# A change to a kernel

A Trainium2 kernel in raw Bass. Each change is traced through the code before it is run; then its result is given, and at the end why.

## The inputs

From the reference program:

~~~python
D_MODEL = 1024
BATCH = 1
SEQ = 256
DEPTH = 1
CHUNK = 64
Q_BLOCK = 2 * CHUNK
HEAD_DIM = 64
CONV_CH = 256
CONV_W = 3
SB_HEADS = 6
FOX_HEADS = 6
SB_DIM = SB_HEADS * HEAD_DIM
FOX_DIM = FOX_HEADS * HEAD_DIM
D_MIX = CONV_CH + SB_DIM + FOX_DIM
D_IN = 3 * CONV_CH + 3 * SB_DIM + 3 * FOX_DIM + FOX_HEADS
N_MOD = 6
N_EXPERTS = 32
TOP_K = 4
D_EXPERT = D_MODEL
SWIGLU_ALPHA = 1.702
SWIGLU_LIMIT = 7.0
EPS = 1e-6
DEPTH_2 = 2
CTX_LEN = 256
GRID_W = 64
NA_HEADS = 6
NA_WIN_ROWS = 8
NA_WIN_COLS = 16
GLA_HEADS = 4
GLA_DK = 32
GLA_DV = 64
GLA_RANK = 16
GLA_GATE_NORM = 16.0
GLA_CHUNK = 64
GQA_Q_HEADS = 6
GQA_KV_HEADS = 2
GQA_REP = GQA_Q_HEADS // GQA_KV_HEADS
Q_BLOCK_2 = 128
ROPE_THETA = 10000.0
ROPE_AXIS_PAIRS = HEAD_DIM // 4
FFN_HIDDEN = ((8 * D_MODEL + 3 * 256 - 1) // (3 * 256)) * 256
NA_W = NA_HEADS * HEAD_DIM
GLA_KW = GLA_HEADS * GLA_DK
GLA_VW = GLA_HEADS * GLA_DV
GQA_QW = GQA_Q_HEADS * HEAD_DIM
GQA_KVW = GQA_KV_HEADS * HEAD_DIM
LN_EPS = 1e-5
def setup_inputs(seed=0):
    out = dict(first_inputs(seed))
    for name, value in second_inputs(seed + 1).items():
        if name != "x":
            out[name + "_2"] = value
    return out
def setup_inputs(seed=0):
    import zlib
    import numpy as np
    out = dict(_drawn_inputs(seed))
    spreads = {}
    factors = {'sb_q_g': 5.863,
     'sb_k_g': 6.691,
     'fox_q_g': 6.221,
     'fox_k_g': 4.97,
     'router_b': 3.468,
     'b_mlp1': 8.0,
     'b_mlp2': 8.0,
     'ctx_2': 4.228,
     'b_ada_2': 5.556,
     'na_rpb_2': 64.0,
     'gla_wa2_2': 6.472,
     'gla_ba_2': 45.082,
     'gla_norm_w_2': 8.0,
     'gqa_qnorm_w_2': 8.0,
     'gqa_knorm_w_2': 8.0}
    for name, (base, spread) in spreads.items():
        noise = np.random.default_rng([zlib.crc32(name.encode()), seed]).standard_normal(out[name].shape)
        drawn = base * np.exp(spread * noise) if base else spread * noise
        out[name] = jnp.asarray(drawn.astype(out[name].dtype))
    for name, factor in factors.items():
        out[name] = (out[name] * factor).astype(out[name].dtype)
    return out
~~~

## The kernel

This version passes the check below. Parts that the changes do not touch are left out, as marked.

~~~python
from contextlib import ExitStack, contextmanager
import numpy as np
import concourse.bass as bass
from concourse import mybir
F32 = mybir.dt.float32
F32R = mybir.dt.float32r
U32 = mybir.dt.uint32
I32 = mybir.dt.int32
ALU = mybir.AluOpType
ACT = mybir.ActivationFunctionType
AX_X = mybir.AxisListType.X
P = 128
D = 1024
KC = D // P
S = 256
HD = 64
HEADS = 6
CONV = 256
EXPERTS = 32
TOPK = 4
HIDDEN = 2816
FC = HIDDEN // P
# ... lines 23 to 29 stand in the diff
EPS_RMS = 1e-6
EPS_LN = 1e-5
ALPHA = (2.0 * LAYERS) ** 0.25
NEG = -1e30
SWIGLU_LIMIT = 7.0
SWIGLU_ALPHA = 1.702
PARTS = 2
PIECES = ((0, 6), (6, 11))
SLOTS = 4
CW = 256
# ... lines 40 to 47 left out
def shape_tables():
    i = np.arange(P)
    f = np.float32
    t = {
# ... lines 52 to 55 left out
        "halves": (i[:, None] // 64 == i[None, :] // 64).astype(f),
        "headmask": ((i[:, None] // GDK == np.arange(GH)[None, :]) * GDK ** -0.5).astype(f),
        "headdiag": (i[:, None] // GDK == np.arange(GH * GDV)[None, :] // GDV).astype(f),
# ... lines 59 to 65 stand in the diff
    strict = i[None, :] < i[:, None]
    t["causal"] = np.concatenate([z, np.where(causal, 0, NEG)], 1).astype(f)
    t["strictneg"] = np.concatenate([z, np.where(strict, 0, NEG)], 1).astype(f)
    t["strict01"] = np.concatenate([z + 1, strict], 1).astype(f)
    c, k = i % 64, np.arange(64)
    lo = np.clip(c - 8, 0, 48)
# ... lines 72 to 92 left out
    return np.concatenate(list(t.values()), axis=1)
def pack(parts):
    at, where = 0, {}
# ... lines 96 to 98 left out
    return np.ascontiguousarray(np.concatenate(list(parts.values()), axis=1)), where
def feature_columns(v):
    return np.asarray(v).reshape(-1, P).T
def row(v):
    return np.tile(np.asarray(v).reshape(1, -1), (P, 1))
def packed_vectors(a):
    v = {
        "c": feature_columns(a["c"][0]),
        "cc": np.stack([feature_columns(a["c_2"][0]), feature_columns(a["c_ctx_2"])], 2).reshape(P, -1),
        "norm1_g": feature_columns(a["norm1_g"][0]),
        "norm2_g": feature_columns(a["norm2_g"][0]),
# ... lines 110 to 117 stand in the diff
        "f_b": row(a["fox_f_b"][0]),
        "sb_q_g": row(a["sb_q_g"][0]), "sb_k_g": row(a["sb_k_g"][0]),
# ... lines 120 to 140 left out
        self.sem, self.base, self.count = sem, 0, 0
    def one(self):
        self.count += 1
        return 1
    def at(self, n):
        return self.base + n
class Builder:
    def __init__(self, nc, dram, where):
        self.nc, self.dram, self.where = nc, dram, where
        self.ctx = ExitStack()
        self.counters = []
        self.names = {}
    def sb(self, name, shape, dt=F32, ctx=None):
        self.names[name] = self.names.get(name, 0) + 1
        if self.names[name] > 1:
            name += f"_{self.names[name]}"
        return (ctx or self.ctx).enter_context(self.nc.sbuf_tensor(name, shape, dt))
    def counter(self, name):
        s = Counter(self.ctx.enter_context(self.nc.semaphore(name)))
        self.counters.append(s)
        return s
# ... lines 162 to 167 left out
    def vec(self, name):
        at, n = self.where[name]
        return self.vecs[:, at:at + n]
    def tab(self, name):
        at, n = self.twhere[name]
        return self.tables[:, at:at + n]
    def allocate(self):
        nc = self.nc
        self.bank = [self.ctx.enter_context(nc.psum_tensor(f"bank{i}", [P, 512], F32)) for i in range(8)]
        self.ring = self.sb("ring", [P, SLOTS, KC, CW])
        self.landed = [self.ctx.enter_context(nc.semaphore(f"landed{i}")) for i in range(SLOTS)]
# ... lines 179 to 186 left out
        self.pe_ready = self.counter("pe_ready")
        self.dve_ready = self.counter("dve_ready")
# ... lines 189 to 197 left out
        self.turned = self.counter("turned")
# ... lines 199 to 202 left out
        self.gate_ready = self.counter("gate_ready")
# ... lines 204 to 209 left out
        self.tables = self.sb("tables", [P, self.dram["tables"].shape[1]])
# ... lines 211 to 217 left out
    def plan_chunks(self):
        d, plan, shape = self.dram, [], []
        def add(a, k0, kn, c0, width):
            half = (kn + 1) // 2
# ... lines 222 to 234 left out
        self.n_moe = len(plan)
# ... lines 236 to 258 left out
        self.next_use = 0
    def refill(self, sp, chunks):
        end = min(self.next_issue + chunks, self.issue_end)
        for n in range(self.next_issue, end):
            if n >= SLOTS:
                counter, value = self.free_at[n - SLOTS]
                sp.wait_ge(counter.sem, value)
            for (kk, cc), src in self.plan[n]:
                sp.dma_start(self.ring[:, n % SLOTS, kk, cc], src).then_inc(self.landed[n % SLOTS], 16)
        self.next_issue = end
    def plan_use(self, groups, whole=()):
        v, split, first = self.sums_ready.count, self.lo_ready.count, self.next_use
# ... lines 271 to 284 left out
        first = self.next_use
# ... lines 286 to 289 left out
        return dict(first=first, x0=x0, chunks=x1 - x0, bias=bias, nv=nv)
# ... lines 291 to 297 left out
    def side_step(self, pe, side, step):
        x, quarter = step // 4, step % 4
        nv, n = side["nv"], side["first"] + x
        w, landed = self.slot(n)
        cond = self.cond if nv == 1 else self.cond_pair
        if quarter == 0:
# ... lines 304 to 306 left out
            pe.wait_ge(self.landed[n % SLOTS], landed)
# ... lines 308 to 312 left out
    def side_last(self, pe, side):
        pe.wait_ge(self.rows_taken.sem, self.rows_taken.at(side["chunks"]))
        self.side_turn(side, side["chunks"] - 1).then_inc(self.rows_turned.sem, self.rows_turned.one())
    def side_copy(self, eng, copy, side, x):
        eng.wait_ge(self.rows_summed.sem, self.rows_summed.at(x + 1))
# ... lines 318 to 320 left out
        nv, c0, c1 = side["nv"], 2 * side["x0"], 2 * (side["x0"] + side["chunks"])
# ... lines 322 to 329 left out
    def split_buffers(self, name, depth, ctx):
        return [self.sb(f"{name}_{part}", [P, depth, KC, CW], F32R, ctx=ctx) for part in ("whi", "wlo")]
# ... lines 332 to 334 left out
        src, landed = self.slot(first + x)
# ... lines 336 to 343 left out
        src, _ = self.slot(first + x)
# ... lines 345 to 364 left out
        nv, c, pair = 1, self.cond[:, :, :], self.cond_pair[:, :, :]
        src, src_pair = (self.vec(x).rearrange("p (k v) -> p k v", k=KC) for x in ("c", "cc"))
# ... lines 367 to 408 left out
            def _(sp):
                self.refill(sp, chunks)
    def rms_modulate(self, gain, shift, scale):
        nc = self.nc
        total = self.bank[0][:, 0:S]
# ... lines 414 to 433 left out
            def _(pe):
                for k in range(KC):
                    pe.wait_ge(self.dve_ready.sem, self.dve_ready.at(k + 1))
                    mm = nc.tensor.matmul(total, self.tab("ones")[:, 0:P], self.h[:, k, S:2 * S],
                                          start=(k == 0), stop=(k == KC - 1))
                mm.then_inc(self.pe_ready.sem, self.pe_ready.one())
# ... lines 440 to 466 left out
        chunks = len(layout)
# ... lines 468 to 530 left out
            def _(dve):
                for i in nth:
                    self.split_low(dve, bufs, n, i, nth[i])
                    if i == 0:
                        self.input_low(dve, x, width)
            @block.sync
            def _(sp):
                self.refill(sp, chunks)
# ... lines 539 to 548 left out
                        mm = nc.tensor.transpose(self.bank[g % 8][0:rows, P * b:P * b + P], src, self.tab("ident"))
                    mm.then_inc(self.pe_ready.sem, self.pe_ready.one())
            @block.scalar
            def _(act):
                for g in range(0, len(jobs), 2):
                    sources, rows, dst = jobs[g]
                    act.wait_ge(self.pe_ready.sem, self.pe_ready.at(g + 1))
                    nc.scalar.copy(dst, self.bank[g % 8][0:rows, 0:P * len(sources)])\
                        .then_inc(self.act_ready.sem, self.act_ready.one())
            @block.vector
            def _(dve):
                for g in range(1, len(jobs), 2):
                    sources, rows, dst = jobs[g]
                    dve.wait_ge(self.pe_ready.sem, self.pe_ready.at(g + 1))
                    nc.vector.tensor_copy(dst, self.bank[g % 8][0:rows, 0:P * len(sources)])\
                        .then_inc(self.dve_ready.sem, self.dve_ready.one())
    def attention(self, units, name, side=None):
        nc = self.nc
        count = len(units)
        ident = self.tab("ident")
# ... lines 569 to 616 left out
                def _(sp):
                    self.refill(sp, side["chunks"])
# ... lines 619 to 721 left out
            def _(act):
                for i in range(4):
                    self.split_high(act, bufs, n, i)
                    if i == 0:
                        self.input_high(act, x, width)
# ... lines 727 to 745 left out
            def _(sp):
                self.refill(sp, 4)
# ... lines 748 to 787 left out
    def conv_and_gates(self, tok, conv, vpad, ctx):
# ... lines 789 to 794 left out
        side = self.plan_side(SIDES1["conv"], "b_ada", 1)
# ... lines 796 to 799 left out
        with self.stage() as block:
# ... lines 801 to 824 left out
            def _(sp):
                self.refill(sp, side["chunks"])
# ... lines 827 to 863 left out
            def _(dve):
# ... lines 865 to 873 left out
                for t in range(2):
                    for kind in range(2):
# ... lines 876 to 879 left out
                        nc.vector.reduce_sum(ms[:, t, kind, :], v, AX_X).then_inc(step.sem, step.one())
# ... lines 881 to 893 left out
                for t in range(2):
                    for kind in range(2):
# ... lines 896 to 900 left out
                        for q in range(2):
                            g = self.vec(("sb_" if kind == 0 else "fox_") + ("q_g" if q == 0 else "k_g"))
                            dst = v[:, 6 * q:6 * q + 6, :] if kind == 0 else fox[:, t, 6 * q:6 * q + 6, 0:HD]
# ... lines 904 to 937 left out
            def _(pe):
                for c in range(4):
                    pe.wait_ge(self.dve_ready.sem, self.dve_ready.at(c + 1))
                    nc.tensor.matmul(self.bank[c][:, :], self.tab("halves"),
                                                       sq[:, 2 * c:2 * c + 2, :], start=True, stop=True)\
                                                           .then_inc(self.pe_ready.sem, self.pe_ready.one())
# ... lines 944 to 952 left out
    def experts(self):
        with ExitStack() as ctx:
            comb = self.sb("moe_comb", [P, 2, EXPERTS], ctx=ctx)
            comb_t = self.sb("moe_comb_t", [EXPERTS, S], ctx=ctx)
# ... lines 957 to 965 stand in the diff
            self.mixture(comb_t, b2, ctx)
    def route(self, comb, comb_t, b2, ctx):
# ... lines 968 to 978 left out
        place_t = self.sb("rt_place_t", [EXPERTS, S], ctx=ctx)
        n_own = self.sb("rt_n_own", [EXPERTS, 1], ctx=ctx)
        after = self.sb("rt_after", [EXPERTS, 1], ctx=ctx)
# ... lines 982 to 993 stand in the diff
        side = self.plan_side((0, FRONT2), "b_ada0", 2)
        with self.stage() as block:
            @block.sync
            def _(sp):
                self.load(sp, b2[:, :], self.dram["b_mlp2"][0])
                self.refill(sp, side["chunks"])
                sp.wait_ge(self.loaded, self.n_loaded)
            @block.tensor
            def _(pe):
# ... lines 1003 to 1007 left out
                for x, (t, half) in enumerate(pieces):
# ... lines 1009 to 1011 left out
                    mm.then_inc(self.turned.sem, self.turned.one())
# ... lines 1013 to 1017 left out
                    mm = nc.tensor.transpose(self.bank[1][0:EXPERTS, P * t:P * t + P], comb[:, t, :], self.tab("ident"))
# ... lines 1019 to 1032 left out
                for t in range(2):
                    c = slice(P * t, P * t + P)
                    nc.tensor.matmul(tables[:, 0, t, 0:ITEMW], place_t[:, c], owns[:, :], start=True, stop=False)
# ... lines 1036 to 1061 stand in the diff
                        .then_inc(step.sem, step.one())
                dve.wait_ge(step.sem, step.count)
# ... lines 1064 to 1095 left out
                nc.vector.tensor_copy(comb_t[:, :], self.bank[1][0:EXPERTS, 0:S]).then_inc(step.sem, step.one())
                dve.wait_ge(self.pe_ready.sem, self.pe_ready.at(3))
                nc.vector.tensor_scalar(n_own[:, :], among[:, S - 1:S], 0.5, None, ALU.is_gt).then_inc(step.sem, step.one())
# ... lines 1099 to 1107 left out
                nc.vector.tensor_tensor(begin[:, :], ends, n_own[:, :], ALU.subtract).then_inc(step.sem, step.one())
                dve.wait_ge(step.sem, step.count)
                nc.vector.tensor_scalar(owns[:, :], items, begin[:, :], None, ALU.is_ge).then_inc(step.sem, step.one())
# ... lines 1111 to 1116 left out
                nc.vector.tensor_tensor(less[:, :], less[:, :], owns[:, :], ALU.mult)\
                    .then_inc(self.dve_ready.sem, self.dve_ready.one())
# ... lines 1119 to 1133 stand in the diff
                for x, (t, half) in enumerate(pieces):
                    act.wait_ge(self.turned.sem, self.turned.at(x + 1))
                    nc.scalar.copy(self.turned_h[:, t, 512 * half:512 * half + 512], self.bank[4 + x][:, :])\
# ... lines 1137 to 1141 left out
                e.then_inc(self.act_ready.sem, self.act_ready.one())
                for x in range(side["chunks"]):
# ... lines 1144 to 1353 stand in the diff
            def _(dve):
                for d in range(KC):
                    nc.vector.scalar_tensor_tensor(self.res[:, d, 0:S], acc(d), self.mod[:, 5, d, 0:1],
                                                   self.res[:, d, 0:S], ALU.mult, ALU.add)
            @block.sync
            def _(sp):
                self.refill(sp, SLOTS)
# ... lines 1361 to 1376 left out
    def layer_norm(self, width, gain, bias, l):
        nc = self.nc
        total, spread = self.bank[0][:, 0:width], self.bank[1][:, 0:width]
# ... lines 1380 to 1385 left out
                    mm = nc.tensor.matmul(total, self.tab("ones")[:, 0:P], self.res[:, k, 0:width],
                                          start=(k == 0), stop=(k == KC - 1))
# ... lines 1388 to 1390 left out
                    mm = nc.tensor.matmul(spread, self.tab("ones")[:, 0:P], self.h[:, k, 0:width],
                                          start=(k == 0), stop=(k == KC - 1))
# ... lines 1393 to 1425 left out
    def feed_forward(self, width, vectors):
        nc = self.nc
        fp = FC // PARTS
        with ExitStack() as ctx:
            hid = [self.sb(f"ff_hid_{part}", [P, fp, width], F32R, ctx=ctx) for part in ("hi", "lo")]
            sig = self.sb("ff_sig", [P, 2, width], ctx=ctx)
# ... lines 1432 to 1434 left out
            total = PARTS * (fp + outs)
            lows, highs = self.lo_ready.count, self.hi_ready.count
            n = self.plan_use([1] * total)
            for part in range(PARTS):
                at = part * (fp + outs)
                with self.stage() as block:
                    @block.tensor
                    def _(pe):
                        for f in range(fp):
# ... lines 1444 to 1446 left out
                            for side in range(2):
                                hi, lo = (b[:, (at + f) % 2, :, P * side:P * side + P] for b in bufs)
# ... lines 1449 to 1457 left out
                    def _(act):
# ... lines 1459 to 1461 left out
                        for f in range(fp):
# ... lines 1463 to 1466 left out
                            nc.scalar.activation(sig[:, f % 2, :], self.bank[2 * (f % 4)][:, 0:width], ACT.Sigmoid)\
                                .then_inc(self.gate_ready.sem, self.gate_ready.one())
                    @block.vector
                    def _(dve):
# ... lines 1471 to 1476 left out
                        for f in range(fp):
                            self.split_low(dve, bufs, n, at + f + 1, highs + at + f + 2 - self.hi_ready.base)
                            s = sig[:, f % 2, :]
                            dve.wait_ge(self.gate_ready.sem, self.gate_ready.at(f + 1))
# ... lines 1481 to 1486 left out
                            nc.vector.tensor_copy(hid[0][:, f, :], s).then_inc(step.sem, step.one())
# ... lines 1488 to 1491 left out
                    def _(sp):
                        self.refill(sp, fp)
# ... lines 1494 to 1509 left out
                    def _(act):
                        for m in range(at + 1, min(at + outs + 1, total)):
                            self.split_high(act, bufs, n, m)
# ... lines 1513 to 1526 left out
                    def _(sp):
                        self.refill(sp, outs)
# ... lines 1529 to 1532 left out
            def _(sp):
                self.load(sp, bias[:, :, :, :], self.dram["na_bias"][l])
                sp.wait_ge(self.loaded, self.n_loaded)
            @block.vector
            def _(dve):
                dve.wait_ge(self.loaded, self.n_loaded)
                mask = self.tab("colneg").unsqueeze(1).to_broadcast([P, HEADS * 4, 64])
                for t in range(2):
                    v = bias[:, t, :, :].rearrange("p h (r c) -> p (h r) c", c=64)
                    nc.vector.tensor_tensor(v, v, mask, ALU.add)
    def linear_and_norms(self, tok, vz, tiles, asking, l):
        nc = self.nc
        side = self.plan_side(SIDES[l]["norms"], f"b_ada{l}", 2)
# ... lines 1546 to 1561 left out
            def _(pe):
                for step in range(4 * side["chunks"]):
                    self.side_step(pe, side, step)
                self.side_last(pe, side)
            @block.sync
            def _(sp):
                self.refill(sp, side["chunks"])
# ... lines 1569 to 1655 left out
                def _(pool):
                    nc.gpsimd.memset(wa[:, :, :], 0.0).then_inc(self.pool_ready.sem, self.pool_ready.one())
                    nc.gpsimd.memset(cum[:, :, :, 0:1], 0.0).then_inc(self.pool_ready.sem, self.pool_ready.one())
                    pool.wait_ge(self.pool_ready.sem, self.pool_ready.at(2))
                @block.tensor
                def _(pe):
                    pe.wait_ge(self.loaded, self.n_loaded)
                    for e in range(2):
                        mm = nc.tensor.matmul(self.bank[e][:, :], wa[:, e, :], lr, start=True, stop=True)
                    mm.then_inc(self.pe_ready.sem, self.pe_ready.one())
# ... lines 1666 to 1696 left out
                            nc.vector.tensor_tensor_scan(cum[:, e, s, 1:S + 1], self.tab("ones"),
                                                                  gate[:, e, S * s:S * s + S], 0.0, ALU.mult, ALU.add)\
# ... lines 1699 to 1703 left out
                    def _(sp):
                        self.refill(sp, side["chunks"])
# ... lines 1706 to 1758 left out
        side = self.plan_side(SIDES[l][f"stream{s}"], f"b_ada{l}", 2)
# ... lines 1760 to 1869 left out
                def _(sp):
                    self.refill(sp, side["chunks"])
# ... lines 1872 to 1982 left out
            def _(sp):
                self.load(sp, self.dram["out"], self.res[:, :, 0:S])
                sp.wait_ge(self.loaded, self.n_loaded)
# ... lines 1986 to 2016 left out
~~~

## The check

Each version is built for the chip and then run in the instruction-level simulator with its race detector on. The run must end, and the outputs must be finite and agree with the reference within bounds. A version can fail by a data race, a semaphore race, a deadlock, NaN or inf, wrong values, a read of memory that it has not written, or a refusal by the build. The simulator fills memory that was never written with NaN and refuses most reads of bytes that still belong to an earlier tile.

## Change 1, to the kernel above

~~~diff
--- before.py
+++ after.py
@@ -23,7 +23,8 @@
 LAYERS = 2
 GH, GDK, GDV = 4, 32, 64
 KV_HEADS = 2
-PLACES = P
+PLACES = 64
+PAIR = 2 * PLACES
 ITEMS = EXPERTS + TOPK * S // PLACES
 ITEMW = ITEMS + ITEMS % 2 + 2
 LEVELS = (128, 64, 32, 16, 8, 4, 2, 1)
@@ -59,7 +60,8 @@
         "iota": np.tile(np.arange(ITEMW, dtype=f), (P, 1)),
         "places": np.tile(np.arange(1, PLACES + 1, dtype=f), (P, 1)),
         "line": i.astype(f)[:, None],
-        "line1": (i + 1).astype(f)[:, None],
+        "line4": np.tile(4 * i.astype(f)[:, None], (1, P)),
+        "quarter": np.repeat((i[:, None] - np.arange(4)[None, :]).astype(f), PLACES, axis=1),
     }
     z = np.zeros((P, P), f)
     causal = i[None, :] <= i[:, None]
@@ -110,8 +112,7 @@
         "out_norm_g": feature_columns(a["out_norm_g"][0]),
         "b_ada": feature_columns(a["b_ada"][0]),
         "conv_w": a["conv_w"][0].reshape(3, 2, P).transpose(2, 1, 0).reshape(P, 6),
-        "b_glu": a["b_mlp1"][0][:, ::2].reshape(EXPERTS * KC, P).T,
-        "b_lin": a["b_mlp1"][0][:, 1::2].reshape(EXPERTS * KC, P).T,
+        "b_mlp1": a["b_mlp1"][0].reshape(4 * EXPERTS, 512),
         "router_b": row(a["router_b"][0]),
         "router_w": a["router_w"][0].reshape(KC, P, EXPERTS).transpose(1, 0, 2).reshape(P, -1),
         "w_f": a["w_in"][0][:, 3072:3078].reshape(KC, P, 6).transpose(1, 0, 2).reshape(P, -1),
@@ -957,9 +958,9 @@
             b2 = self.sb("moe_b2", [EXPERTS, D], ctx=ctx)
             self.item_place = self.sb("moe_item_place", [P, 2, ITEMW], ctx=ctx)
             self.item_gate = self.sb("moe_item_gate", [P, 2, ITEMW], ctx=ctx)
+            self.item_row = self.sb("moe_item_row", [P, ITEMW], ctx=ctx)
             self.item_expert = self.sb("moe_item_expert", [1, ITEMW], I32, ctx=ctx)
-            self.n_items = self.sb("moe_n_items", [1, 1], I32, ctx=ctx)
-            self.put_back = self.sb("moe_put_back", [P, ITEMS, S], mybir.dt.bfloat16, ctx=ctx)
+            self.n_pairs = self.sb("moe_n_pairs", [1, 1], I32, ctx=ctx)
             self.turned_h = self.sb("moe_turned_h", [P, 2, D], ctx=ctx)
             with ExitStack() as inner:
                 self.route(comb, comb_t, b2, inner)
@@ -982,12 +983,14 @@
         begin = self.sb("rt_begin", [EXPERTS, 1], ctx=ctx)
         owns = self.sb("rt_owns", [EXPERTS, ITEMW], ctx=ctx)
         less = self.sb("rt_less", [EXPERTS, ITEMW], ctx=ctx)
+        pairs = self.sb("rt_pairs", [1, 1], ctx=ctx)
         raw = self.bank[0][:, 0:2 * EXPERTS].rearrange("p (t e) -> p t e", e=EXPERTS)
         rw = self.vec("router_w").rearrange("p (k e) -> p k e", e=EXPERTS)
         among = self.bank[2][0:EXPERTS, 0:S]
         ends = self.bank[2][0:EXPERTS, S:S + 1]
         tables = self.bank[3][:, 0:256].rearrange("p (a t i) -> p a t i", a=2, t=2)
-        ids, total = self.bank[3][0:1, 256:256 + ITEMW], self.bank[3][0:1, 320:321]
+        ids, used = self.bank[3][0:1, 256:256 + ITEMW], self.bank[3][0:1, 320:320 + ITEMW]
+        first_rows = self.bank[3][:, 384:384 + ITEMW]
         items = self.tab("iota")[0:EXPERTS, :]
         upto, ones = self.tab("upto"), self.tab("ones")
         pieces = [(t, half) for t in range(2) for half in range(2)]
@@ -1036,26 +1039,17 @@
                     nc.tensor.matmul(tables[:, 0, t, 0:ITEMW], ones[0:EXPERTS, 0:P], less[:, :], start=False, stop=True)
                     nc.tensor.matmul(tables[:, 1, t, 0:ITEMW], comb_t[:, c], owns[:, :], start=True, stop=True)
                 nc.tensor.matmul(ids, self.tab("line")[0:EXPERTS, :], owns[:, :], start=True, stop=True)
-                nc.tensor.matmul(total, n_own[:, :], ones[0:EXPERTS, 0:1], start=True, stop=True)\
+                nc.tensor.matmul(used, ones[0:EXPERTS, 0:1], owns[:, :], start=True, stop=True)
+                nc.tensor.matmul(first_rows, self.tab("line4")[0:EXPERTS, :], owns[:, :], start=True, stop=True)\
                     .then_inc(self.pe_ready.sem, self.pe_ready.one())
-                pe.wait_ge(self.dve_ready.sem, self.dve_ready.at(6))
-                for g in range(ITEMS // 2):
-                    if g >= 3:
-                        pe.wait_ge(self.dve_ready.sem, self.dve_ready.at(6 + g - 2))
-                    for i in (2 * g, 2 * g + 1):
-                        for t in range(2):
-                            c0 = S * (i % 2) + P * t
-                            mm = nc.tensor.matmul(self.bank[g % 3][:, c0:c0 + P],
-                                                  self.item_place[:, t, i:i + 1].to_broadcast([P, P]),
-                                                  self.tab("ident"), start=True, stop=True)
-                    mm.then_inc(self.pe_ready.sem, self.pe_ready.one())
-                    if 18 + g < 4 * side["chunks"]:
-                        self.side_step(pe, side, 18 + g)
+                for step in range(18, 4 * side["chunks"]):
+                    self.side_step(pe, side, step)
                 self.side_last(pe, side)
             @block.vector
             def _(dve):
                 step = self.dve_step
-                nc.vector.tensor_scalar(self.vec("b_lin"), self.vec("b_lin"), 1.0, None, ALU.add)
+                b_lin = self.vec("b_mlp1").rearrange("p (c two) -> p two c", two=2)[:, 1, :]
+                nc.vector.tensor_scalar(b_lin, b_lin, 1.0, None, ALU.add)
                 dve.wait_ge(self.pe_ready.sem, self.pe_ready.at(1))
                 nc.vector.tensor_tensor(
                     lg[:, :, :], raw, self.vec("router_b").unsqueeze(1).to_broadcast([P, 2, EXPERTS]), ALU.add)\
@@ -1119,15 +1113,12 @@
                 dve.wait_ge(self.pe_ready.sem, self.pe_ready.at(5))
                 nc.vector.tensor_copy(self.item_gate[:, :, :], tables[:, 1, :, 0:ITEMW])
                 nc.vector.tensor_copy(self.item_expert[:, :], ids)
-                nc.vector.tensor_copy(self.n_items[:, :], total)
-                nc.vector.tensor_copy(self.item_place[:, :, :], tables[:, 0, :, 0:ITEMW])\
-                    .then_inc(self.dve_ready.sem, self.dve_ready.one())
-                for g in range(ITEMS // 2):
-                    dve.wait_ge(self.pe_ready.sem, self.pe_ready.at(6 + g))
-                    nc.vector.tensor_scalar(self.put_back[:, 2 * g:2 * g + 2, :],
-                                            self.bank[g % 3][:, :].rearrange("p (i t) -> p i t", t=S),
-                                            self.tab("line1"), None, ALU.is_equal)\
-                                                .then_inc(self.dve_ready.sem, self.dve_ready.one())
+                nc.vector.tensor_copy(self.item_row[:, :], first_rows)
+                nc.vector.reduce_sum(pairs[:, :], used.rearrange("p (i two) -> p two i", two=2)[:, 0, :], AX_X)\
+                    .then_inc(step.sem, step.one())
+                nc.vector.tensor_copy(self.item_place[:, :, :], tables[:, 0, :, 0:ITEMW])
+                dve.wait_ge(step.sem, step.count)
+                nc.vector.tensor_copy(self.n_pairs[:, :], pairs[:, :])
                 self.side_bias(dve, side)
             @block.scalar
             def _(act):
@@ -1144,210 +1135,193 @@
                     self.side_copy(act, nc.scalar.copy, side, x)
     def mixture(self, comb_t, b2, ctx):
         nc = self.nc
-        per, n2 = 12, 4
-        assert per % SLOTS == 0 and n2 == SLOTS and self.n_moe % SLOTS == 0 and self.n_moe == self.next_use
-        w2hi, w2lo = self.split_buffers("moe", n2, ctx)
-        hid = [self.sb(f"moe_hid_{part}", [P, KC, PLACES], F32R, ctx=ctx) for part in ("hi", "lo")]
-        y = [self.sb(f"moe_y_{part}", [PLACES, n2, CW], F32R, ctx=ctx) for part in ("hi", "lo")]
-        back = self.sb("moe_back", [PLACES, S], F32R, ctx=ctx)
-        gate = self.sb("moe_gate", [PLACES, 2], ctx=ctx)
-        mark = self.sb("moe_mark", [P, 1], ctx=ctx)
-        x = self.h[:, :, 2 * P:3 * P]
-        glu, lin, sig = (self.h[:, 2 * m:2 * m + 2, 3 * P:4 * P] for m in range(3))
-        sel = self.h[:, 0:2, 0:PLACES]
+        assert self.n_moe % SLOTS == 0 and self.n_moe == self.next_use
+        slots, chunks, products = 12, 24, 9
+        more = self.sb("moe_ring", [P, slots - SLOTS, KC, CW], ctx=ctx)
+        piece = lambda j: (self.ring[:, j % slots, :, :] if j % slots < SLOTS else more[:, j % slots - SLOTS, :, :])\
+            .rearrange("p a b -> p (a b)").rearrange("p (k c) -> p k c", k=4)
+        x = self.sb("moe_x", [P, KC, PAIR], ctx=ctx)
+        hid = self.sb("moe_hid", [P, KC, PAIR], ctx=ctx)
+        glu, lin, sig, act_out = (self.sb(f"moe_{n}", [P, 2, 256], ctx=ctx) for n in ("glu", "lin", "sig", "act"))
+        y = self.sb("moe_y", [PAIR, D], ctx=ctx)
+        back = self.sb("moe_back", [PAIR, S], ctx=ctx)
+        sel = self.sb("moe_sel", [P, 2, PAIR], ctx=ctx)
+        gated = self.sb("moe_gated", [P, 2, PAIR], ctx=ctx)
+        row_of = self.sb("moe_row_of", [P, 4, PAIR], ctx=ctx)
+        ident, b1 = self.tab("ident"), self.vec("b_mlp1")
+        quarter_of = self.tab("quarter").rearrange("p (q c) -> p q c", q=4)
         acc = lambda d: self.bank[4 + d // 2][:, S * (d % 2):S * (d % 2) + S]
-        gates = self.bank[1][0:PLACES, 500:501]
-        sums, highs = self.counter("moe_sums"), self.counter("moe_highs")
-        dve_low, pool_low = self.counter("moe_dve_low"), self.counter("moe_pool_low")
-        glus, sigs, pairs = self.counter("moe_glus"), self.counter("moe_sigs"), self.counter("moe_pairs_read")
-        hidden, step = self.counter("moe_hidden"), self.counter("moe_dve_step")
-        y_high, y_low = self.counter("moe_y_high"), self.counter("moe_y_low")
-        sel_ready, back_ready = self.counter("moe_sel_ready"), self.counter("moe_back_ready")
-        gathered, x_ready = self.counter("moe_gathered"), self.counter("moe_x_ready")
-        next_gate, gate_ready = self.counter("moe_next_gate"), self.counter("moe_gate_ready")
-        gates_summed, put = self.counter("moe_gates_summed"), self.counter("moe_put")
-        landed = [self.counter(f"moe_landed{i}").sem for i in range(SLOTS)]
-        trips = lambda eng: eng.value_load(self.n_items[0:1, 0:1], min_val=1, max_val=ITEMS)
+        out = [self.bank[o % 2] for o in range(6)]
+        misc = lambda half: self.bank[2 + half][:, 0:S]
+        halves_done = self.counter("moe_halves_done")
+        glus, lins, mults, sigs = (self.counter(f"moe_{n}") for n in ("glus", "lins", "mults", "sigs"))
+        hidden, turned, turned_taken = (self.counter(f"moe_{n}") for n in ("hidden", "turned_now", "turned_taken"))
+        y_taken, sel_ready, rows_ready = (self.counter(f"moe_{n}") for n in ("y_taken", "sel_ready", "rows_ready"))
+        landed = [self.counter(f"moe_landed{i}").sem for i in range(slots)]
+        trips = lambda eng: eng.value_load(self.n_pairs[0:1, 0:1], min_val=1, max_val=ITEMS // 2)
         expert_of = lambda eng, i: eng.value_load(self.item_expert[0:1, bass.ds(i, 1)], min_val=0, max_val=EXPERTS - 1)
-        def gather():
-            for k in range(KC):
-                for t in range(2):
-                    mm = nc.tensor.matmul(self.bank[2 + k // 4][:, PLACES * (k % 4):PLACES * (k % 4 + 1)],
-                                          self.turned_h[:, t, P * k:P * k + P], sel[:, t, :],
-                                          start=(t == 0), stop=(t == 1))
-            return mm
-        def gather_gates(i):
-            for t in range(2):
-                mm = nc.tensor.matmul(gates, sel[:, t, :], self.item_gate[:, t, bass.ds(i, 1)],
-                                      start=(t == 0), stop=(t == 1))
-            return mm
         with self.stage() as block:
             @block.tensor
             def _(pe):
                 n = trips(pe)
+                def gather(g, half):
+                    for k in (2 * g, 2 * g + 1):
+                        for t in range(2):
+                            mm = nc.tensor.matmul(misc(half)[:, PAIR * (k % 2):PAIR * (k % 2) + PAIR],
+                                                  self.turned_h[:, t, P * k:P * k + P], sel[:, t, :],
+                                                  start=(t == 0), stop=(t == 1))
+                    mm.then_inc(turned.sem, 1)
+                def free(i, at):
+                    pe.wait_ge(turned_taken.sem, i * products + (4 + at))
+                def turn_hidden(i, q, half):
+                    pe.wait_ge(hidden.sem, i * 4 + (q + 1))
+                    for j in range(2):
+                        mm = nc.tensor.transpose(misc(half)[:, PAIR * j:PAIR * j + PAIR],
+                                                 act_out[:, q % 2, P * j:P * j + P], ident)
+                    mm.then_inc(turned.sem, 1)
+                def pieces_of(i, o, lhs):
+                    for h in range(2):
+                        for m in range(2):
+                            j = 4 * o + 2 * h + m
+                            pe.wait_ge(landed[j % slots], i * 32 + 16 * (j // slots + 1))
+                        for k in range(4 * h, 4 * h + 4):
+                            if o >= 4 and k == 6:
+                                free(i, 9)
+                            for m in range(2):
+                                mm = nc.tensor.matmul(out[o][PLACES * m:PLACES * m + PLACES, :],
+                                                      lhs[:, k, PLACES * m:PLACES * m + PLACES],
+                                                      piece(4 * o + 2 * h + m)[:, k % 4, :],
+                                                      start=(o >= 4 and k == 0), stop=(k == KC - 1),
+                                                      skip_group_check=True)
+                        mm.then_inc(halves_done.sem, 1)
+                def first(i, q):
+                    nc.tensor.matmul(out[q][:, :], row_of[:, q, :], b1, start=True, stop=False, skip_group_check=True)
+                    pieces_of(i, q, x)
+                def put_back(half):
+                    for d in range(4 * half, 4 * half + 4):
+                        nc.tensor.matmul(acc(d), y[:, P * d:P * d + P], back[:, :], start=False, stop=False,
+                                         skip_group_check=True)
                 for d in range(KC):
                     mm = nc.tensor.matmul(acc(d), b2[:, P * d:P * d + P], comb_t[:, :], start=(d % 2 == 0), stop=False,
                                           skip_group_check=True)
-                mm.then_inc(put.sem, 1)
-                pe.wait_ge(sel_ready.sem, 2)
-                gather_gates(0).then_inc(gates_summed.sem, 1)
-                gather().then_inc(gathered.sem, 1)
-                pe.wait_ge(next_gate.sem, 1)
-                def put_back(i, c):
-                    pe.wait_ge(y_low.sem, i * n2 + (c + 1))
-                    for d in (2 * c, 2 * c + 1):
-                        for part in range(2):
-                            mm = nc.tensor.matmul(acc(d), y[part][:, c, P * (d % 2):P * (d % 2) + P], back[:, :],
-                                                  start=False, stop=False, skip_group_check=True)
-                    return mm
+                    if d < slots // 2:
+                        mm.then_inc(halves_done.sem, 1)
+                pe.wait_ge(sel_ready.sem, 1)
+                for g in range(4):
+                    if g >= 2:
+                        pe.wait_ge(turned_taken.sem, g - 1)
+                    gather(g, 1 - g % 2)
                 with pe.Fori(0, n) as i:
-                    pe.wait_ge(x_ready.sem, i * 2 + 2)
-                    for j in range(KC):
-                        pe.wait_ge(landed[j % SLOTS], i * 96 + 32 * (j // SLOTS + 1))
-                        if j >= 2:
-                            pe.wait_ge(pairs.sem, i * KC + (j - 1))
-                        w = self.ring[:, j % SLOTS, :, :].rearrange("p k (c two) -> p k two c", two=2)
-                        for half in range(2):
-                            for k in range(KC):
-                                mm = nc.tensor.matmul(self.bank[j % 2][:, S * half:S * half + PLACES],
-                                                      w[:, k, half, :], x[:, k, :], start=(k == 0), stop=(k == KC - 1))
-                        mm.then_inc(sums.sem, 1)
-                    pe.wait_ge(sel_ready.sem, i * 2 + 4)
-                    gather().then_inc(gathered.sem, 1)
-                    pe.wait_ge(back_ready.sem, i + 1)
-                    for c in range(n2):
-                        if c < 3:
-                            pe.wait_ge(dve_low.sem, i * 3 + (3 + c + 1))
-                        else:
-                            pe.wait_ge(pool_low.sem, i + 2)
-                        for k in range(KC):
-                            if c == 0:
-                                pe.wait_ge(hidden.sem, i * KC + (k + 1))
-                            if c == 1 and k == 0:
-                                gather_gates(i + 1)
-                            for term, (w, hp) in enumerate(((w2hi, hid[0]), (w2lo, hid[0]), (w2hi, hid[1]))):
-                                mm = nc.tensor.matmul(self.bank[c % 2][:, 0:CW], hp[:, k, :], w[:, c, k, :],
-                                                      start=(k == 0 and term == 0), stop=(k == KC - 1 and term == 2))
-                        mm.then_inc(sums.sem, 1)
-                        if c >= 1:
-                            put_back(i, c - 1)
-                    put_back(i, n2 - 1).then_inc(put.sem, 1)
+                    pe.wait_ge(rows_ready.sem, i + 1)
+                    free(i, 0)
+                    first(i, 0)
+                    first(i, 1)
+                    turn_hidden(i, 0, 0)
+                    first(i, 2)
+                    turn_hidden(i, 1, 1)
+                    first(i, 3)
+                    free(i, 1)
+                    turn_hidden(i, 2, 0)
+                    pe.wait_ge(sel_ready.sem, i + 2)
+                    for g in range(4):
+                        free(i, 2 + g)
+                        gather(g, 1 - g % 2)
+                    free(i, 6)
+                    for t in range(2):
+                        mm = nc.tensor.transpose(misc(1)[:, P * t:P * t + P], gated[:, t, :], ident)
+                    mm.then_inc(turned.sem, 1)
+                    free(i, 7)
+                    turn_hidden(i, 3, 0)
+                    pieces_of(i, 4, hid)
+                    pieces_of(i, 5, hid)
+                    pe.wait_ge(y_taken.sem, i * 2 + 1)
+                    put_back(0)
+                    pe.wait_ge(y_taken.sem, i * 2 + 2)
+                    put_back(1)
             @block.scalar
             def _(act):
                 n = trips(act)
-                def take_x(i):
-                    act.wait_ge(gathered.sem, i + 1)
-                    for half in range(2):
-                        nc.scalar.copy(x[:, 4 * half:4 * half + 4, :],
-                                       self.bank[2 + half][:, :].rearrange("p (k s) -> p k s", s=PLACES))\
-                                           .then_inc(x_ready.sem, 1)
-                def high(i, c):
-                    act.wait_ge(landed[c], i * 96 + 96)
-                    nc.scalar.copy(w2hi[:, c, :, :], self.ring[:, c, :, :]).then_inc(highs.sem, 1)
-                take_x(0)
+                def take(dst, half):
+                    nc.scalar.copy(dst, misc(half).rearrange("p (k c) -> p k c", k=2)).then_inc(turned_taken.sem, 1)
+                def sigmoid(i, q):
+                    act.wait_ge(glus.sem, i * 4 + (q + 1))
+                    nc.scalar.activation(sig[:, q % 2, :], glu[:, q % 2, :], ACT.Sigmoid, scale=SWIGLU_ALPHA)\
+                        .then_inc(sigs.sem, 1)
+                for g in range(4):
+                    act.wait_ge(turned.sem, g + 1)
+                    take(x[:, 2 * g:2 * g + 2, :], 1 - g % 2)
                 with act.Fori(0, n) as i:
-                    for p in range(KC):
-                        act.wait_ge(glus.sem, i * KC + (p + 1))
-                        nc.scalar.activation(sig[:, p % 2, :], glu[:, p % 2, :], ACT.Sigmoid, scale=SWIGLU_ALPHA)\
-                            .then_inc(sigs.sem, 1)
-                        if p >= 6:
-                            high(i, p - 6)
-                    high(i, 2)
-                    take_x(i + 1)
-                    high(i, 3)
-                    act.wait_ge(gate_ready.sem, i + 1)
-                    for c in range(n2):
-                        act.wait_ge(sums.sem, i * per + (KC + c + 1))
-                        nc.scalar.activation(y[0][:, c, :], self.bank[c % 2][:, 0:CW], ACT.Identity,
-                                             scale=gate[:, 0:1]).then_inc(y_high.sem, 1)
-            @block.gpsimd
-            def _(pool):
-                n = trips(pool)
-                nc.gpsimd.memset(mark[:, :], 0.0).then_inc(pool_low.sem, 1)
-                with pool.Fori(0, n) as i:
-                    pool.wait_ge(put.sem, i + 1)
-                    nc.gpsimd.tensor_copy(back[:, :],
-                                          self.put_back[0:PLACES, bass.ds(i, 1), :].rearrange("p i t -> p (i t)"))\
-                                              .then_inc(back_ready.sem, 1)
-                    pool.wait_ge(highs.sem, i * n2 + n2)
-                    nc.gpsimd.tensor_tensor(w2lo[:, 3, :, :], self.ring[:, 3, :, :], w2hi[:, 3, :, :].bitcast(F32),
-                                            ALU.subtract).then_inc(pool_low.sem, 1)
-                    pool.wait_ge(pool_low.sem, i + 2)
-                    pool.wait_ge(back_ready.sem, i + 1)
+                    sigmoid(i, 0)
+                    for q in range(3):
+                        sigmoid(i, q + 1)
+                        act.wait_ge(turned.sem, i * products + (4 + q + 1))
+                        take(hid[:, 2 * q:2 * q + 2, :], q % 2)
+                    for g in range(4):
+                        act.wait_ge(turned.sem, i * products + (4 + 3 + g + 1))
+                        take(x[:, 2 * g:2 * g + 2, :], 1 - g % 2)
+                    act.wait_ge(turned.sem, i * products + (4 + 8))
+                    take(back[:, :].rearrange("p (k c) -> p k c", k=2), 1)
+                    act.wait_ge(turned.sem, i * products + (4 + 9))
+                    take(hid[:, 6:8, :], 0)
+                    for c in range(2):
+                        act.wait_ge(halves_done.sem, i * 12 + (6 + 8 + 2 * c + 2))
+                        nc.scalar.copy(y[:, 512 * c:512 * c + 512], out[4 + c][:, :]).then_inc(y_taken.sem, 1)
             @block.vector
             def _(dve):
                 n = trips(dve)
-                def low(i, c):
-                    dve.wait_ge(highs.sem, i * n2 + (c + 1))
-                    nc.vector.tensor_tensor(w2lo[:, c, :, :], self.ring[:, c, :, :], w2hi[:, c, :, :].bitcast(F32),
-                                            ALU.subtract).then_inc(dve_low.sem, 1)
                 def select(i):
-                    for t in range(2):
-                        nc.vector.tensor_scalar(sel[:, t, :], self.tab("places"), self.item_place[:, t, bass.ds(i, 1)],
-                                                None, ALU.is_equal).then_inc(sel_ready.sem, 1)
-                for m in range(3):
-                    nc.vector.memset(lin[:, 0, m:m + 1], 0.0).then_inc(dve_low.sem, 1)
+                    for m in range(2):
+                        for t in range(2):
+                            mm = nc.vector.tensor_scalar(sel[:, t, PLACES * m:PLACES * m + PLACES], self.tab("places"),
+                                                         self.item_place[:, t, bass.ds(i * 2 + m, 1)], None,
+                                                         ALU.is_equal)
+                    mm.then_inc(sel_ready.sem, 1)
+                def select_gated(i):
+                    for m in range(2):
+                        for t in range(2):
+                            nc.vector.tensor_scalar(gated[:, t, PLACES * m:PLACES * m + PLACES], self.tab("places"),
+                                                    self.item_place[:, t, bass.ds(i * 2 + m, 1)],
+                                                    self.item_gate[:, t, bass.ds(i * 2 + m, 1)],
+                                                    ALU.is_equal, ALU.mult)
+                def bias_rows(i):
+                    for m in range(2):
+                        mm = nc.vector.tensor_scalar(row_of[:, :, PLACES * m:PLACES * m + PLACES], quarter_of,
+                                                     self.item_row[:, bass.ds(i * 2 + m, 1)], None, ALU.is_equal)
+                    mm.then_inc(rows_ready.sem, 1)
                 select(0)
-                dve.wait_ge(gates_summed.sem, 1)
-                nc.vector.tensor_copy(gate[:, 1:2], gates).then_inc(next_gate.sem, 1)
+                bias_rows(0)
                 with dve.Fori(0, n) as i:
-                    dve.wait_ge(next_gate.sem, i + 1)
-                    nc.vector.tensor_copy(gate[:, 0:1], gate[:, 1:2]).then_inc(gate_ready.sem, 1)
-                    dve.wait_ge(gathered.sem, i + 1)
-                    select(i + 1)
-                    e = expert_of(dve, i)
-                    for p in range(KC):
-                        g, l, s = glu[:, p % 2, :], lin[:, p % 2, :], sig[:, p % 2, :]
-                        bg = self.vec("b_glu")[:, bass.ds(e * KC + p, 1)]
-                        bl = self.vec("b_lin")[:, bass.ds(e * KC + p, 1)]
-                        pair = self.bank[p % 2]
-                        dve.wait_ge(sums.sem, i * per + (p + 1))
-                        nc.vector.tensor_scalar(g, pair[:, 0:PLACES], bg, SWIGLU_LIMIT, ALU.add, ALU.min)\
-                            .then_inc(glus.sem, 1)
-                        nc.vector.tensor_scalar(l, pair[:, S:S + PLACES], bl, SWIGLU_LIMIT + 1, ALU.add, ALU.min)\
-                            .then_inc(pairs.sem, 1)
-                        dve.wait_ge(pairs.sem, i * KC + (p + 1))
-                        nc.vector.scalar_tensor_tensor(l, l, 1 - SWIGLU_LIMIT, g, ALU.max, ALU.mult)\
-                            .then_inc(step.sem, 1)
-                        dve.wait_ge(step.sem, i * (3 * KC) + (3 * p + 1))
-                        dve.wait_ge(sigs.sem, i * KC + (p + 1))
-                        nc.vector.tensor_tensor(l, l, s, ALU.mult).then_inc(step.sem, 1)
-                        dve.wait_ge(step.sem, i * (3 * KC) + (3 * p + 2))
-                        nc.vector.tensor_copy(hid[0][:, p, :], l).then_inc(step.sem, 1)
-                        dve.wait_ge(step.sem, i * (3 * KC) + (3 * p + 3))
-                        nc.vector.tensor_tensor(hid[1][:, p, :], l, hid[0][:, p, :].bitcast(F32),
-                                                ALU.subtract).then_inc(hidden.sem, 1)
-                        if p == 6:
-                            low(i, 0)
-                    low(i, 1)
-                    low(i, 2)
-                    for c in range(n2):
-                        dve.wait_ge(y_high.sem, i * n2 + (c + 1))
-                        if c == 1:
-                            nc.vector.tensor_copy(gate[:, 1:2], gates).then_inc(next_gate.sem, 1)
-                        nc.vector.scalar_tensor_tensor(y[1][:, c, :], self.bank[c % 2][:, 0:CW], gate[:, 0:1],
-                                                       y[0][:, c, :].bitcast(F32), ALU.mult, ALU.subtract)\
-                                                           .then_inc(y_low.sem, 1)
-                    dve.wait_ge(y_low.sem, i * n2 + n2)
+                    for q in range(4):
+                        u = out[q][:, :].rearrange("p (c two) -> p two c", two=2)
+                        g, l, s = glu[:, q % 2, :], lin[:, q % 2, :], sig[:, q % 2, :]
+                        dve.wait_ge(halves_done.sem, i * 12 + (6 + 2 * q + 2))
+                        nc.vector.tensor_scalar(g, u[:, 0, :], SWIGLU_LIMIT, None, ALU.min).then_inc(glus.sem, 1)
+                        nc.vector.tensor_scalar(l, u[:, 1, :], SWIGLU_LIMIT + 1, 1 - SWIGLU_LIMIT, ALU.min, ALU.max)\
+                            .then_inc(lins.sem, 1)
+                        if q == 0:
+                            select_gated(i)
+                            select(i + 1)
+                        dve.wait_ge(lins.sem, i * 4 + (q + 1))
+                        nc.vector.tensor_tensor(l, l, g, ALU.mult).then_inc(mults.sem, 1)
+                        if q == 3:
+                            bias_rows(i + 1)
+                        dve.wait_ge(mults.sem, i * 4 + (q + 1))
+                        dve.wait_ge(sigs.sem, i * 4 + (q + 1))
+                        nc.vector.tensor_tensor(act_out[:, q % 2, :], l, s, ALU.mult).then_inc(hidden.sem, 1)
+                    dve.wait_ge(hidden.sem, i * 4 + 4)
             @block.sync
             def _(sp):
                 w1 = self.dram["w_mlp1"][0].rearrange("e (c p) n -> e p c n", p=P)
                 w2 = self.dram["w_mlp2"][0].rearrange("e (c p) n -> e p c n", p=P)
                 n = trips(sp)
                 with sp.Fori(0, n) as i:
-                    e = expert_of(sp, i)
-                    for j in range(per):
-                        if j < 3:
-                            sp.wait_ge(dve_low.sem, i * 3 + (j + 1))
-                        elif j == 3:
-                            sp.wait_ge(pool_low.sem, i + 1)
-                        else:
-                            sp.wait_ge(sums.sem, i * per + (j - 3))
-                        w, c = (w1, j) if j < KC else (w2, j - KC)
-                        for half in range(2):
-                            src = w[bass.ds(e, 1), :, 4 * half:4 * half + 4, c * CW:(c + 1) * CW]
-                            sp.dma_start(self.ring[:, j % SLOTS, 4 * half:4 * half + 4, :],
-                                         src.rearrange("e p c n -> (e p) c n")).then_inc(landed[j % SLOTS], 16)
+                    e = [expert_of(sp, i * 2 + m) for m in range(2)]
+                    for j in range(chunks):
+                        o, h, m = j // 4, j // 2 % 2, j % 2
+                        w, c = (w1, o) if o < 4 else (w2, o - 4)
+                        sp.wait_ge(halves_done.sem, i * 12 + (j // 2 + 1))
+                        src = w[bass.ds(e[m], 1), :, 4 * h:4 * h + 4, 512 * c:512 * c + 512]
+                        sp.dma_start(piece(j), src.rearrange("e p c n -> (e p) c n")).then_inc(landed[j % slots], 16)
         self.issue_end = len(self.plan)
         with self.stage() as block:
             @block.vector
~~~

### Trace

1. The hunks in order.
   - Constants: PLACES 128→64, PAIR=128, so ITEMS=32+16=48 and ITEMW=50.
   - Tables: `line4` [P,128] and `quarter` [P,256] replace `line1`.
   - Vectors: `b_mlp1` [128,512] replaces `b_glu` and `b_lin`.
   - `experts`: adds `item_row` and `n_pairs`; drops `n_items` and `put_back`.
   - `route` views: `used` and `first_rows` in bank 3, plus `pairs`.
   - `route` PE/DVE: the put_back loop goes, its waits and increments with it.
   - `mixture`: rewritten over pairs of items, 12 weight slots, banks 0-1 for products, 2-3 for turns, 4-7 for sums; Pool unused.

2. Bank 3 columns. `tables` spans 0:256 with an inner size of 64, and 50 fits. `ids` is 256:306, `used` 320:370, `first_rows` 384:434, so nothing overlaps. Each late matmul has start=True; that clears written bits, not data, as the Trainium skill's PSUM page states, and no later one accumulates there.

3. Does `n_pairs` count pairs? `used` holds 1 for each owned item. The sum over even i of 50 gives ceil(items/2), at most 24, matching `max_val=ITEMS // 2`. `pairs` is written with an increment, and `dve.wait_ge(step.sem, step.count)` precedes the copy to I32. The copy's readers are in the next stage.

4. Removed waits in `route`. The PE wait for dve_ready.at(6) and the DVE waits for pe_ready.at(6+g) go together with their increments. The side steps from 18 on now run in `range(18, 4*chunks)` without that DVE wait. Their bank and one of their waits are in lines left out. Whether lines 1099 to 1116 count up to four items for one expert is likewise unseen.

5. Bias. Row 4e+q of `b1` is expert e's columns 512q:512q+512. `item_row` is 4e on all partitions; `quarter` is p−q repeated 64 times, so `row_of` is 1 exactly at p=4e+q. Shapes are [P,4,64] on both sides. The +1 goes to odd columns, the linear half. An unused item has row 0 and gets expert 0's bias, but place 0 matches none of 1..64, so `gated` is zero and the finite result is dropped.

6. Indices. The last trip is i=23; `select(i+1)` and `bias_rows(i+1)` read 48 and 49, below 50. `expert_of` reaches 47.

7. Weight slots. A ring slot has 8·256=2048 fp32, viewed as 4×512. For j=4o+2h+m, the DMA takes rows 4h..4h+3 and columns 512c, and PE reads `[:, k % 4, :]`. Six primers raise halves_done to 6. At i=0, j=0..11 need 1..6; j=12 needs 7, which is the half that read pieces 0 and 1 in slots 0 and 1. j=23 needs 12. At i=1, j=0 needs 13: primers plus seven halves, the seventh having read pieces 12 and 13. Every reuse follows its reader. The landed wait is 32i+16 or 32i+32; two DMAs of 16 per slot and trip, the second held until the first is consumed, so increments cannot mix.

8. Accumulation bits. For o<4 the bias matmul with start=True writes all 128 partitions and 512 columns of the bank; the rest accumulate. For o=4,5 each m starts at k=0 on partitions 64m..64m+63, quadrants 0-1 or 2-3, which are disjoint zero regions. Interleaving the two groups therefore does not harm either. Acc banks: even d starts, odd d finds cleared bits and overwrites, then all put_backs add.

9. Banks 0 and 1. Is out[2] written while DVE still reads out[0]? `turn_hidden(i,0,0)` waits hidden 4i+1, which follows both reads, and precedes first(i,2). out[3] follows turn 1, out[4] follows turn 2, out[5] follows turn 3. The next trip's first(0) and first(1) follow both y_taken waits. PE, ACT and DVE thus never share these banks.

10. Banks 2 and 3. Nine turns per trip: hid 0,1,2 in banks 2,3,2; gathers in 3,2,3,2; gated in 3; hid 3 in 2. Turn 3 has free 1; gathers have free 2,3,4,5, each exactly the last take of the same bank. The gated turn has free 6 (gather 2, bank 3); turn 9 has free 7 (gather 3, bank 2). Turns 1 and 2 follow free(i,0), all earlier takes. Initially gathers 2 and 3 wait takes 1 and 2. ACT uses the same halves in the same order.

11. SBUF reuse. `act_out[0]` at q=2 is written after halves_done for first 2, and PE put turn 0 before it; q=3 likewise has turn 1, and the next trip's q=0,1 have turns 2,3. `sel` is rewritten after first(i,0), later than the gathers that read it. `gated` is rewritten at the same point, after its transpose; its new contents precede the sel_ready increment on the FIFO Vector queue. `row_of` is rewritten after first(i,3) completes. `x` is taken after a gather that follows first(i,3); `hid`, `back` and `y` follow the PE readers in order, since matmuls complete in program order.
   `sig` and `glu` alternate: g(q) is behind the wait for sigs of q−1, and sigmoid q is behind glus of q, later than the product that read that half.

12. Do the waits cycle? ACT: sig0, sig1, take hid0, sig2, take hid1, sig3, take hid2. PE: first0, first1, turn0, first2, turn1, first3, turn2. sig1 needs first1, before turn0; sig2 needs first2, which needs hidden 1 from sig0; sig3 needs first3, which needs hidden 2. Turn3 needs hidden 4, from sig3. pieces 4 reads hid 0..5 after free 7 and hid 6,7 after `free(i, 9)`. ACT's y wait is 12i+16, exactly 6+10. No cycle appears.

13. Operands and mathematics. hid chunk 2q+j holds hidden columns 256q+128j, matching w2's rows. The clamps give min 8 and max −6 on lin+1. `back` is gated transposed, slot by token, and b2 comes through comb_t. DVE has one PSUM input per instruction, pointer scalars are both fp32, and fp32 matmuls of N=512 fill one bank.

14. Space and semaphores. Removed near 103 KB per partition (w2 parts 65536, put_back 20480, rest); new near 91 KB (`more` 65536 included). Tables grow about 1.3 KB. Moe semaphores stay 23.

15. Forecast. No printed line gives a fault. The riskiest new access is DVE's `gated` feeding a PE transpose with no increment of its own; `pe.wait_ge(sel_ready.sem, i + 2)`, met by a later DVE instruction, closes it. What remains open is in left-out lines: the item counting, the side steps' bank, and the room for larger tables in other stages. A pass is expected.

Verdict before the run: it passes the check (chance of passing: 80 in 100).

### Result

The version passed the check. It also gave the right result on a Trainium2 chip.

## Why change 1 passed

A near version failed with a data race:

~~~text
PsumBankConflict: PSUM bank conflict (core 0): Activation READ(bank2) and the earlier PE WRITE(bank2) both use PSUM bank 2, partitions 0-31, and nothing orders them: the earlier instruction is PE instruction #1358 and engine Activation is only synchronized with PE instructions through #1354.
Prior Instruction I-3112 :  PE Matmult out=[dt.float32@bank2_set+128:[[512, 128], [1, 128]]] in=[dt.float32@moe_sel_set+128:[[256, 128], [1, 128]], dt.float32@moe_turned_h_set+1408:[[2048, 128], [1, 128]]] start_tensor_calc=False stop_tensor_calc=True tile_size=(128, 128) tile_position=(0, 0)  update:S[moe_turned_now]++1
[cut]
~~~

From that version to this one:

~~~diff
--- before.py
+++ after.py
@@ -1152,6 +1152,6 @@
         quarter_of = self.tab("quarter").rearrange("p (q c) -> p q c", q=4)
         acc = lambda d: self.bank[4 + d // 2][:, S * (d % 2):S * (d % 2) + S]
-        out = [self.bank[(0, 1, 3)[o % 3]] for o in range(6)]
-        misc = lambda half: self.bank[2][:, S * half:S * half + S]
+        out = [self.bank[o % 2] for o in range(6)]
+        misc = lambda half: self.bank[2 + half][:, 0:S]
         halves_done = self.counter("moe_halves_done")
         glus, lins, mults, sigs = (self.counter(f"moe_{n}") for n in ("glus", "lins", "mults", "sigs"))
~~~

The easiest place to break is the turn area that PE writes while Activation empties it. Gathers 0 and 1 are issued with no wait between them (`if g >= 2`), so gather 1 may be running while `take` reads gather 0. `misc = lambda half: self.bank[2 + half][:, 0:S]` puts gather 0 in bank 3 and gather 1 in bank 2. Each later turn waits through `free` or `turned_taken` for the last take of its own bank.

The near version had both halves in `self.bank[2]`. Its message names PE #1358, output `bank2_set+128`, `moe_turned_h_set+1408`: 1024+3·128, so t=1, k=3, the last matmul of gather 1, in half 0. Activation was synchronized only through #1354, four matmuls earlier, the end of gather 0. Its read is therefore likely `take` of gather 0, from the other columns of the same bank.

The deciding rule comes from the message and the Trainium skill's PSUM page: two engines must be ordered per bank and quadrant, and disjoint columns do not help. Giving bank 3 to the turns leaves the products banks 0 and 1; the `hidden` and `y_taken` waits order their reuse.

The trace in hindsight. Step 10 decided it: it gave each turn its bank and matched each wait to that bank's last take, nine per trip. Its "Initially gathers 2 and 3 wait takes 1 and 2" holds; it did not spell out that gathers 0 and 1 run unwaited, which is where the near version failed. Step 9 settled the two-bank products. Recounted: 23 semaphores, 91136 bytes of new mixture buffers, 1308 bytes of table growth.

Step 15 named `gated` as the riskiest access, though the near failure lay in the turn banks. Step 4 and the doubts of step 15 rested on left-out lines; the pass settles item counting for these inputs, the side steps' bank, and room.

To carry over. When a change lets one engine fill a PSUM area while another empties a neighbouring one, list every write and read by bank, the unwaited first ones included, and check that each wait covers the last read of that whole bank, not only of its columns.
